# A change to a kernel

A Trainium2 kernel in raw Bass. Each change is traced through the code before it is run; then its result is given, and at the end why.

## The inputs

From the reference program:

~~~python
D_MODEL = 1024
BATCH = 1
SEQ = 256
DEPTH = 1
D_MIX = D_MODEL
CONV_WIDTH = D_MIX // 2
CONV_GROUPS = 8
CONV_K = 3
GLA_WIDTH = D_MIX - CONV_WIDTH
GLA_HEADS = 4
GLA_DV = GLA_WIDTH // GLA_HEADS
GLA_DK = GLA_DV // 2
GLA_RANK = 16
GLA_NORMALIZER = 16.0
GLA_CHUNK = 64
N_EXPERTS = 32
TOP_K = 4
D_FF = D_MODEL
SWIGLU_LIMIT = 7.0
SWIGLU_ALPHA = 1.702
MOE_BLOCK = 256
RMS_EPS = 1e-5
D_IN = 3 * CONV_WIDTH + 2 * GLA_HEADS * GLA_DK + 2 * GLA_WIDTH + GLA_RANK
kernel_name = "hybrid_conv_gla_moe_block"
_drawn_inputs = setup_inputs
def setup_inputs(seed: int = 0) -> dict:
    key = jax.random.key(seed)
    ks = jax.random.split(key, 17)
    f32 = jnp.float32
    def nrm(k, shape, scale):
        return jax.random.normal(k, shape, f32) * scale
    return {
        "x": nrm(ks[0], (BATCH, SEQ, D_MODEL), 1.0),
        "norm_mix_g": 1.0 + nrm(ks[1], (DEPTH, D_MODEL), 0.02),
        "w_in": nrm(ks[2], (DEPTH, D_MODEL, D_IN), D_MODEL ** -0.5),
        "conv_w": nrm(ks[3], (DEPTH, CONV_K, CONV_WIDTH), CONV_K ** -0.5),
        "w_gk_up": nrm(ks[4], (DEPTH, GLA_RANK, GLA_HEADS * GLA_DK), GLA_RANK ** -0.5),
        "b_gk_up": nrm(ks[5], (DEPTH, GLA_HEADS * GLA_DK), 0.1),
        "gla_norm_g": 1.0 + nrm(ks[6], (DEPTH, GLA_DV), 0.02),
        "w_out": nrm(ks[7], (DEPTH, D_MIX, D_MODEL), D_MIX ** -0.5),
        "norm_ffn_g": 1.0 + nrm(ks[8], (DEPTH, D_MODEL), 0.02),
        "w_router": nrm(ks[9], (DEPTH, D_MODEL, N_EXPERTS), D_MODEL ** -0.5),
        "b_router": nrm(ks[10], (DEPTH, N_EXPERTS), 0.01),
        "w_gate_up": nrm(ks[11], (DEPTH, N_EXPERTS, D_MODEL, 2 * D_FF), D_MODEL ** -0.5),
        "b_gate_up": nrm(ks[12], (DEPTH, N_EXPERTS, 2 * D_FF), 0.02),
        "w_down": nrm(ks[13], (DEPTH, N_EXPERTS, D_FF, D_MODEL), D_FF ** -0.5),
        "b_down": nrm(ks[14], (DEPTH, N_EXPERTS, D_MODEL), 0.02),
        "norm_final_g": 1.0 + nrm(ks[15], (D_MODEL,), 0.02),
    }
def setup_inputs(seed=0):
    import zlib
    import numpy as np
    out = dict(_drawn_inputs(seed))
    spreads = {}
    factors = {'gla_norm_g': 3.248,
     'b_router': 2.917,
     'b_gate_up': 6.225,
     'b_down': 7.204,
     'norm_final_g': 2.868}
    for name, (base, spread) in spreads.items():
        noise = np.random.default_rng([zlib.crc32(name.encode()), seed]).standard_normal(out[name].shape)
        drawn = base * np.exp(spread * noise) if base else spread * noise
        out[name] = jnp.asarray(drawn.astype(out[name].dtype))
    for name, factor in factors.items():
        out[name] = (out[name] * factor).astype(out[name].dtype)
    return out
~~~

## The kernel

This version passes the check below. Parts that the changes do not touch are left out, as marked.

~~~python
import numpy as np
import concourse.bass as bass
from concourse import mybir
from contextlib import ExitStack
P = 128
D = 1024
T = 256
TT = T // P
KT = D // P
CONV = 512
CT = CONV // P
TAPS = 3
# ... lines 13 to 15 left out
PAIRS = HEADS // 2
CH = 64
# ... lines 18 to 21 left out
E = 32
# ... lines 23 to 31 left out
SPLITS = P // E
assert SPLITS == 4
COL_BGK, COL_GLA, COL_CONV, COL_FFN = 0, 2, 3, 3 + TAPS * CT
NCOLS = COL_FFN + KT
FIRST_KS = ((0, 1), (1, 2), (2, 4), (4, KT))
GPAD = 64
CHUNK = 4096
SLOT_BYTES = 4 * CHUNK
RING = 12
# ... lines 41 to 43 left out
QK, VV, GG, UU, CC, BB, WO = range(7)
BLOCKED = (GG, UU, CC, BB)
PRODUCTS, SUMS, PARTS, QUADS = 7, 4, 4, 4
ITEM_CHUNKS = 6
HALF = 512
FREE = 11
ORDER = (FREE, 2, 3, 4, 5, 6, 7, 8, 9, 0, 1, 10)
IN_PARTS = {10: 2, 12: 4, 13: 2, 14: 2, 15: 2, 16: 2, 17: 2}
QUARTER = 256
# ... lines 53 to 62 left out
def mix_slot(m):
    return m % MIX_SLOTS
# ... lines 65 to 68 left out
LOAD_ORDER = load_order()
# ... lines 70 to 79 left out
        self.first, self.odd = first, odd
# ... lines 81 to 108 left out
def build(nc, x, x_cols, cols_in, w_qk, w_in, w_gk_down, w_gk_up, w_out, w_router, b_router, w_expert, b_gate_up, w_down_last, b_down, norm_final_g, out):
# ... lines 110 to 114 left out
    AX = mybir.AxisListType
# ... lines 116 to 119 left out
    with ctx:
        def sem(name):
            return ctx.enter_context(nc.semaphore(name))
        def at(name, shape, offset, dt=f32):
            return nc.alloc_sbuf_tensor_at(name, shape, dt, offset=LOW + offset)
        def row(names, offset, limit):
            made = []
            for name, shape, dt in names:
                made.append(at(name, shape, offset, dt))
                offset += -(-4 * int(np.prod(shape[1:])) // 32) * 32
            assert offset <= limit, (names[0][0], offset, limit)
            return made
        def slot_at(i):
            return KEPT + ORDER.index(i) * SLOT_BYTES
# ... lines 134 to 136 left out
        ring = [ring_pair[ORDER.index(i) // 2][:, ORDER.index(i) % 2 * CHUNK:(ORDER.index(i) % 2 + 1) * CHUNK] for i in range(RING)]
        xs = at("x_sb", [P, TT, D], 0)
        y_t = at("y_t", [P, KT, T], 8192)
# ... lines 140 to 145 left out
        (p_t, bdn, gates_t, bias_t, ident, ones, before, slot1, gates, rank1, chosen, table,
         cols, ss, ss3, rest, root, var, lnv, rstd, tmp2, eps_c, one_c, n_items, cnt, more, block_c, boff_c, exp_c, place, extra1,
         hot, n_f, lmax, four, ngt, ssh, minus_half) = row((
# ... lines 149 to 152 left out
             ("cols", [P, NCOLS], f32), ("ss", [P, TT], f32),
             ("ss3", [P, 3], f32), ("rest", [P, 2], f32), ("root", [P, TT], f32), ("var", [P, TT], f32), ("lnv", [P, TT], f32), ("rstd", [P, TT], f32), ("tmp2", [P, TT], f32),
             ("eps_c", [P, 1], f32), ("one_c", [P, 1], f32), ("n_items", [1, 2], i32), ("cnt", [E, 1], f32),
             ("more", [E, BLOCKS - 1], f32), ("block_c", [E, BLOCKS - 1], f32), ("boff_c", [E, BLOCKS - 1], f32),
             ("exp_c", [E, 1], f32), ("place", [E, BLOCKS - 1], f32), ("extra1", [E, EXTRA], f32),
             ("hot", [E, BLOCKS - 1, EXTRA], f32), ("n_f", [1, BLOCKS - 1], f32),
             ("lmax", [P, TT, 8], f32), ("four", [P, TT, 8], f32), ("ngt", [P, TT], f32), ("ssh", [P, 2, TT], f32), ("minus_half", [P, 1], f32)), 20480, KEPT)
        before_at = 20480 + 4 * 1024 + 2048 + 2 * 512
# ... lines 161 to 169 stand in the diff
            ("reset", [P, PAIRS * NCH, CH], f32), ("wgk", [P, KT, QUAD], f32), ("gkl", [P, T], f32)),
            slot_at(6), slot_end(6))
        qk, k_dec, q_dec, e_pos, k_row, wgu = row((
# ... lines 173 to 180 stand in the diff
        v_row, state, sc = row((
            ("v_row", [P, TT, HEADS * DV], f32), ("state", [P, NCH - 1, PAIRS, 2, DV], f32),
            ("sc", [P, TT, HEADS, P], f32)), slot_at(8), slot_end(8))
# ... lines 184 to 195 stand in the diff
        g_bc = at("g_bc", [P, D], slot_at(SPARE[0]) + 8192)
        slot1x = at("slot1x", [P, BLOCKS, P], slot_at(SPARE[0]) + 12288)
        act_last = at("act_last", [P, F // P, SLOTS], slot_at(SPARE[0]) + 14336)
        x_t_last = at("x_t_last", [P, KT, SLOTS], slot_at(SPARE[1]))
        p_t_last = at("p_t_last", [P, T], slot_at(SPARE[1]) + 2048)
# ... lines 201 to 206 left out
        bank = [ctx.enter_context(nc.psum_tensor(f"bank{i}", [P, 512], f32)) for i in range(4)]
# ... lines 208 to 215 left out
        s_late = sem("router_weights_loaded")
        s_bias = sem("expert_biases_loaded")
        s_gfin = sem("g_final_loaded")
        s_slot = [sem(f"slot{i}_loaded") for i in range(RING)]
# ... lines 220 to 225 left out
        s_ss = sem("squares_summed")
# ... lines 227 to 232 left out
        s_wr = sem("router_weights_scaled")
        s_h = sem("h_ready")
        s_tr = sem("transposed")
        s_trA = sem("transposed_kept_act")
# ... lines 237 to 243 left out
        s_prod = sem("block_product_ready")
# ... lines 245 to 248 left out
        s_quad = sem("quadrant_ready")
# ... lines 250 to 262 left out
        s_o = sem("o_ready")
        s_osq = sem("o_squared")
        s_ms = sem("o_mean_ready")
        s_or = sem("o_rsqrt_ready")
# ... lines 267 to 272 stand in the diff
        s_partk = sem("partial_logits_kept")
        s_id4 = sem("stacked_identity_ready")
        s_lg = sem("logits_ready")
        s_lgk = sem("logits_less_max")
# ... lines 277 to 322 left out
        s_fin = sem("out_ready_dve")
        s_fin1 = sem("out_ready_act")
        s_slot1x = sem("slot_table_ready")
        s_out = sem("out_stored")
# ... lines 327 to 334 stand in the diff
            return ring[mix_slot(c)][:, :].rearrange("p (k n) -> p k n", k=k)
        def w_block(c, m, half):
# ... lines 337 to 344 stand in the diff
        block = ctx.enter_context(nc.Block())
        @block.sync
        def _(sp):
            for i, (k0, k1) in enumerate(FIRST_KS):
                c = slice(GPAD + k0 * T if i else 0, GPAD + k1 * T)
                src = x_cols[P * c.start:P * c.stop].rearrange("(p n) -> p n", p=P)
                sp.dma_start(g_h[:, c], src).then_inc(s_xc[i], 16)
            sp.dma_start(wgk[:, :, :], w_gk_down.rearrange("p (k r) -> p k r", k=KT)).then_inc(s_small, 16)
            sp.dma_start(wgu[:, :, :], w_gk_up.rearrange("r (a p) -> r a p", p=P)).then_inc(s_small, 16)
            for t in range(TT):
                sp.dma_start(xs[:, t, :], x_v[:, t, :]).then_inc(s_x[t], 16)
            for c in range(1, MIX_CHUNKS):
                if c == MIX_SLOTS:
                    sp.dma_start(ring[FREE][:, :], w_expert[0, 0][:, 0:CHUNK]).then_inc(s_slot[FREE], 16)
                if c >= MIX_SLOTS:
                    sp.wait_ge(s_pj, PROJ.index((c - MIX_SLOTS, 1)) + 1)
                src = w_in[c - 1] if c < WO else w_out[c - WO]
                if c == VV:
                    h = slice(0, CHUNK // 2)
                    sp.dma_start(ring[mix_slot(VV)][:, h], src[:, h]).then_inc(s_v0, 16)
                    h = slice(CHUNK // 2, CHUNK)
                    sp.dma_start(ring[mix_slot(VV)][:, h], src[:, h]).then_inc(s_slot[mix_slot(VV)], 16)
                    continue
                sp.dma_start(ring[mix_slot(c)][:, :], src).then_inc(s_slot[mix_slot(c)], 16)
            def load(it, j, e, c=slice(0, CHUNK)):
                at_c = slice(j % 2 * CHUNK + c.start, j % 2 * CHUNK + c.stop)
                if isinstance(e, int):
                    src = w_expert[e, j // 2][:, at_c]
                else:
                    src = w_expert[ds(e, 1), j // 2, :, at_c].rearrange("e p n -> p (e n)")
                sp.dma_start(ring[expert_slot(it, j)][:, c], src).then_inc(s_slot[expert_slot(it, j)], 16)
            def load_loop():
                with sp.Fori(LOOP_FROM, LOOP_TO, 2) as first:
                    for odd in range(2):
                        for i in range(ITEM_CHUNKS // 2):
                            sp.wait_ge(s_used, first * ITEM_CHUNKS + (odd * ITEM_CHUNKS + 2 * i + 1 - RING + 1))
# ... lines 381 to 387 stand in the diff
                        load_loop()
                    continue
                if g > 0:
                    if g < 5:
                        sp.wait_ge(s_prod, PRODUCTS * g)
                    elif g == 5:
# ... lines 394 to 410 stand in the diff
                        sp.wait_ge(s_used, g - RING + 1)
                    if g in IN_PARTS:
                        parts = IN_PARTS[g]
# ... lines 414 to 420 stand in the diff
                                sp.wait_ge(s_quarter, p + 1)
                            else:
                                sp.wait_ge(s_half, g - RING)
                            load(it, j, it, slice(p * CHUNK // parts, (p + 1) * CHUNK // parts))
                    elif (it, j) in PIECES:
                        ends = PIECES[it, j]
                        for p in range(len(ends) - 1):
                            c = slice(ends[p], ends[p + 1])
                            at_c = slice(j % 2 * CHUNK + ends[p], j % 2 * CHUNK + ends[p + 1])
                            src = w_down_last[j - 4][:, c] if (it, j // 4) == (E - 1, 1) else w_expert[it, j // 2][:, at_c]
                            sp.dma_start(ring[expert_slot(it, j)][:, c], src).then_inc(s_piece[it, j][p], 16)
# ... lines 432 to 501 left out
        def _(act_e):
            act_e.preload_act_table_set("natural_log_exp_and_others")
            for i, (k0, k1) in enumerate(FIRST_KS):
                c = slice(k0 * HALF, k1 * HALF)
                src = w_qk[P * c.start:P * c.stop].rearrange("(p n) -> p n", p=P)
                act_e.dma_start(ring[mix_slot(QK)][:, c], src).then_inc(s_qk[i], 16)
            act_e.dma_start(cols[:, :], cols_in).then_inc(s_cols, 16)
            act_e.wait_ge(s_const, 1)
            def square_sum(t, junk):
                act_e.activation(junk, xs[:, t, :], ACT.Square, accum_out=ss[:, t:t + 1]).then_inc(s_ss, 1)
# ... lines 512 to 522 left out
            for t in range(TT):
                act_e.wait_ge(s_ss, t + 1)
                rsqrt(t, ss[:, t:t + 1], eps_c[:, 0:1])
            act_e.dma_start(wr[:, :, :], w_router.rearrange("p (k n) -> p k n", k=KT)).then_inc(s_late, 16)
            act_e.dma_start(br_bc[:, :], b_router.partition_broadcast(P)[:, 0, :]).then_inc(s_late, 16)
# ... lines 528 to 547 left out
            def keep_part(c, p, product, src):
                act_e.wait_ge(s_prod, PRODUCTS * c + product)
                act_e.copy(parts_of[:, p, :, :], src).then_inc(s_part, 1)
            def keep_parts(c):
                act_e.wait_ge(s_quad, QUADS * c)
# ... lines 553 to 558 left out
            act_e.wait_ge(s_quad, QUADS)
            act_e.activation(sil[:, :, :], g_t[:, :, :], ACT.Sigmoid).then_inc(s_sg, 1)
# ... lines 561 to 567 left out
            for i in range(2):
                act_e.wait_ge(s_ms, i + 1)
                o = o_r[:, 2 * i:2 * i + 2, :]
# ... lines 571 to 573 left out
                act_e.activation(o, o, ACT.Exp, scale=-0.5).then_inc(s_or, 1)
            keep_parts(3)
            def keep_x2(n, t, k0, k1, dst_bank):
                act_e.wait_ge(s_tr, n + 1)
                c0 = k0 % 4 * P
# ... lines 579 to 598 stand in the diff
            rsqrt(1, ss3[:, 2:3], rest[:, 0:1])
            act_e.wait_ge(s_lgk, 1)
            act_e.activation(ex[:, :, :], ex[:, :, :], ACT.Exp).then_inc(s_le, 1)
            for f in range(2):
                act_e.wait_ge(s_xg, 1)
# ... lines 604 to 608 left out
            def keep_p_t(it):
                act_e.wait_ge(s_pt, it + 1)
                act_e.copy(p_t_of(it)[:, :], bank[3][:, 0:T]).then_inc(s_ptk, 1)
# ... lines 612 to 683 left out
            def scale(t, c0, c1):
                act_e.activation(y_out[:, t, c0:c1], y_out[:, t, c0:c1], ACT.Copy, scale=rstd[:, t:t + 1]).then_inc(s_fin1, 1)
# ... lines 686 to 692 left out
        def _(dve):
# ... lines 694 to 699 left out
            def rstd_of(t, total, plus):
                c = slice(t, t + 1)
                dve.tensor_scalar(var[:, c], total, -0.5 / D, plus, ALU.mult, ALU.add).then_inc(s_rstd, 1)
                dve.wait_ge(s_rs, made[0] // 3 + 1)
                dve.wait_ge(s_rstd, made[0] + 1)
                dve.scalar_tensor_tensor(out=tmp2[:, c], in0=root[:, c], scalar=root[:, c], in1=var[:, c],
                                         op0=ALU.mult, op1=ALU.mult).then_inc(s_rstd, 1)
# ... lines 707 to 753 left out
            def quadrant(c, m, t, product, src, part):
                dst = quad_of((g_t, u_t, u_pad[:, :, TAPS - 1:], y_t)[c], m, t)
# ... lines 756 to 760 left out
                ins.then_inc(s_quad, 1)
# ... lines 762 to 791 left out
            dve.tensor_tensor(gk_c, lb_c[:, :, CH - 1:CH].broadcast_to([P, PAIRS * NCH, CH]), lb_c,
                              ALU.subtract).then_inc(s_cs, 1)
            dve.wait_ge(s_pkd, 3)
            dve.wait_ge(s_ex, 1)
            dve.scalar_tensor_tensor(out=q_dec[:, :, :], in0=qk[:, 0, :, :], scalar=DK ** -0.5, in1=e_pos[:, :, :],
                                     op0=ALU.mult, op1=ALU.mult).then_inc(s_dec, 1)
            dve.wait_ge(s_ex, 2)
            dve.tensor_tensor(k_dec[:, :, 0, :], qk[:, 1, :, :], e_neg[:, :, :], ALU.mult).then_inc(s_dec, 1)
            dve.wait_ge(s_ex, 3)
            dve.tensor_tensor(k_rem[:, :, :], qk[:, 1, :, :], e_rem[:, :, :], ALU.mult).then_inc(s_dec, 1)
# ... lines 802 to 806 left out
            dve.tensor_tensor(h_sums[:, 0, :, :], h_block(0, 1), h_block(0, 0), ALU.subtract).then_inc(s_ts, 1)
            dve.tensor_tensor(h_sums[:, 1, :, :], h_block(1, 1), h_block(0, 1), ALU.subtract).then_inc(s_ts, 1)
            sum_2(0)
            dve.wait_ge(s_ts, 1)
            dve.tensor_tensor(h_sums[:, 2, :, :], h_block(1, 1), h_sums[:, 0, :, :], ALU.subtract).then_inc(s_ts, 1)
            dve.wait_ge(s_ts, 3)
            dve.tensor_tensor(h_sums[:, 3, :, :], h_block(1, 0), h_sums[:, 2, :, :], ALU.subtract).then_inc(s_ts, 1)
# ... lines 814 to 822 left out
            def keep_scores(b):
                dve.wait_ge(s_sc, b + 1)
                src = bank[5 + b][:, :].rearrange("p (a t c) -> p t a c", a=PAIRS, t=TT)
                for c in range(2):
                    r = slice(CH * c, CH * (c + 1))
                    dve.tensor_copy(sc[r, :, b:HEADS:2, r], src[r, :, :, r]).then_inc(s_sck, 1)
            for n in range(NCH - 1):
                dve.wait_ge(s_kv, n + 1)
                kv = bank[(6, 7, 4)[n]][:, :].rearrange("p (a b v) -> p a b v", a=PAIRS, b=2)
                for b in range(2):
# ... lines 833 to 835 left out
                    else:
                        for a in range(PAIRS):
                            last = (n + 1) * CH - 1
# ... lines 839 to 850 left out
            dve.wait_ge(s_quad, QUADS)
            dve.scalar_tensor_tensor(out=sil[:, :, :], in0=sil[:, :, :], scalar=cols[:, COL_GLA:COL_GLA + 1], in1=g_t[:, :, :],
                                     op0=ALU.mult, op1=ALU.mult).then_inc(s_sil, 1)
# ... lines 854 to 857 left out
            def convolve(i):
                for j in range(TAPS):
                    for c in range(2 * i, 2 * i + 2):
                        w = cols[:, COL_CONV + j * CT + c:COL_CONV + j * CT + c + 1]
                        src = u_pad[:, c, j:j + T]
                        if j == 0:
                            ins = dve.tensor_scalar(conv[:, c, :], src, w, None, ALU.mult)
                        else:
# ... lines 866 to 871 stand in the diff
            quad_11(2)
            sum_1(3)
            sum_3(3)
            quad_22(2)
            quad_21(2)
            dve.wait_ge(s_quad, 2 * QUADS + 3)
            convolve(1)
            quad_12(2)
            dve.wait_ge(s_quad, 2 * QUADS + 4)
# ... lines 881 to 884 left out
            for i in range(2):
                r = slice(2 * i, 2 * i + 2)
                dve.wait_ge(s_or, i + 1)
                link(dve.tensor_tensor(o_r[:, r, :], bank[(7, 4)[i]][:, :].rearrange("p (a t) -> p a t", a=2),
# ... lines 889 to 903 stand in the diff
            def choose(t):
                link(dve.scalar_tensor_tensor(out=lg[:, t, :], in0=bank[4][:, t * E:(t + 1) * E], scalar=rstd[:, t:t + 1],
                                              in1=br_bc[:, :], op0=ALU.mult, op1=ALU.add))
                link(dve.max(out=lmax[:, t, :], in_=lg[:, t, :]))
                link(dve.tensor_copy(four[:, t, 0:TOP], lmax[:, t, 0:TOP]))
                link(dve.match_replace(out=left[:, t, :], in_to_replace=four[:, t, :], in_values=lg[:, t, :], imm_value=-BIG))
                dve.tensor_tensor(chosen[:, t, :], left[:, t, :], lg[:, t, :], ALU.not_equal).then_inc(s_cho, 1)
            def rank_and_place(t):
                dve.wait_ge(s_rk, t + 1)
                link(dve.scalar_tensor_tensor(out=rank1[:, t, :], in0=bank[5][:, t * E:(t + 1) * E], scalar=1.0,
                                              in1=chosen[:, t, :], op0=ALU.add, op1=ALU.mult))
# ... lines 915 to 928 stand in the diff
            link(dve.tensor_tensor(rest[:, 1:2], ss3[:, 0:1], ss3[:, 1:2], ALU.add))
# ... lines 930 to 936 stand in the diff
            rstd_of(1, ss3[:, 2:3], rest[:, 1:2])
            dve.wait_ge(s_lg, 2)
            choose(1)
            rank_and_place(1)
            link(dve.tensor_tensor(ex[:, :, :], lg[:, :, :], lmax[:, :, 0:1].broadcast_to([P, TT, E]), ALU.subtract))
            dve.sem_inc(s_lgk, 1)
            dve.wait_ge(s_le, 1)
            link(dve.tensor_tensor(ex[:, :, :], ex[:, :, :], chosen[:, :, :], ALU.mult))
            link(dve.tensor_reduce(ngt[:, :], ex[:, :, :], AX.X, ALU.add))
            link(dve.reciprocal(ngt[:, :], ngt[:, :]))
            dve.tensor_tensor(gates[:, :, :], ex[:, :, :],
                              ngt[:, :].rearrange("p (t a) -> p t a", a=1).broadcast_to([P, TT, E]), ALU.mult).then_inc(s_gtk, 1)
# ... lines 949 to 958 left out
            def keep_turned(it):
                dve.wait_ge(s_xT, it + 1)
                g = cols[:, COL_FFN:COL_FFN + KT].rearrange("p (a f s) -> p a f s", a=2, s=1)
                dve.tensor_tensor(x_t_of(it)[:, :, :].rearrange("p (a f) s -> p a f s", a=2),
                                  bank[3][:, :].rearrange("p (f a s) -> p a f s", f=4, a=2),
                                  g.broadcast_to([P, 2, 4, SLOTS]), ALU.mult).then_inc(s_xt, 1)
            dve.tensor_copy(gates4[:, :, :, :], gates[:, :, :].rearrange("p t (a e) -> p t a e", a=1)
                            .broadcast_to([P, TT, SPLITS, E])).then_inc(s_gtk, 1)
            for i in range(2):
                dve.wait_ge((s_xT_a, s_xT)[i], 1)
                f = slice(2 * i, 2 * i + 2)
                dve.tensor_tensor(x_t[:, :, :].rearrange("p (a f) s -> p a f s", a=2)[:, :, f, :],
                                  bank[(2, 4)[i]][:, 0:256].rearrange("p (f a s) -> p a f s", f=2, a=2),
                                  cols[:, COL_FFN:COL_FFN + KT].rearrange("p (a f s) -> p a f s", a=2, s=1)[:, :, f, :]
                                  .broadcast_to([P, 2, 2, SLOTS]), ALU.mult).then_inc((s_xt_a, s_xt)[i], 1)
            place_gates(0, slot1[:, :])
            dve.wait_ge(s_gt, 1)
            dve.tensor_copy(gates_t[:, :, :], bank[6][:, 0:T].rearrange("e (t p) -> e t p", t=TT)).then_inc(s_gtk, 1)
# ... lines 977 to 979 left out
            dve.wait_ge(s_bias, 16 * (1 + SPLITS))
            def place_extras():
                dve.wait_ge(s_pref, 1)
                link(dve.tensor_reduce(n_f[0:1, 0:1], bank[3][0:1, 64:64 + BLOCKS - 1], AX.X, ALU.add))
                dve.tensor_scalar(n_items[0:1, 0:1], n_f[0:1, 0:1], float(E), None, ALU.add).then_inc(s_items, 1)
# ... lines 985 to 999 left out
            def activate_half(it, e, h):
# ... lines 1001 to 1003 left out
                dve.tensor_tensor(gu_b[:, :, :, :],
                                  bank[2][:, :].rearrange("p (f a s) -> p a f s", a=2, f=4),
                                  bias_t[:, :, 4 * h:4 * h + 4, ds(e, 1)]
                                  .broadcast_to([P, 2, 4, SLOTS]), ALU.add).then_inc(s_gur, 1)
# ... lines 1008 to 1012 left out
                dve.scalar_tensor_tensor(out=gu_b[:, 1, :, :], in0=gu_b[:, 1, :, :], scalar=1.0,
                                         in1=gu_b[:, 0, :, :], op0=ALU.add, op1=ALU.mult).then_inc(s_um, 1)
                dve.wait_ge(s_sig, it * 2 + (h + 1))
                dve.wait_ge(s_um, it * 2 + (h + 1))
                dve.tensor_tensor(act_of(it)[:, 4 * h:4 * h + 4, :], act_of(it)[:, 4 * h:4 * h + 4, :], gu_b[:, 1, :, :],
                                  ALU.mult).then_inc(s_av, 1)
# ... lines 1019 to 1088 left out
            for nn in range(2):
                c0 = nn * HALF + QUARTER
# ... lines 1091 to 1093 left out
        def _(pe):
            mm = nc.tensor.matmul
# ... lines 1096 to 1125 left out
            def project_blocked(c):
# ... lines 1127 to 1160 left out
                elif c == 3:
                    pe.wait_ge(s_slot[mix_slot(WO)], 16)
# ... lines 1163 to 1171 left out
            for i, (k0, k1) in enumerate(FIRST_KS):
# ... lines 1173 to 1175 left out
                else:
                    project_qk((0, 1), range(k0, k1)).then_inc(s_pj, 1)
                    project_qk((2, 3), range(k0, k1)).then_inc(s_pj, 1)
# ... lines 1179 to 1212 left out
            for b in range(2):
# ... lines 1214 to 1216 left out
                for a in range(PAIRS):
                    for t in range(TT):
                        for c in range(2):
                            c0 = (a * TT + t) * P + c * CH
# ... lines 1221 to 1226 left out
            for b in range(2):
                for a in range(PAIRS):
                    for t in range(TT):
                        h = 2 * a + b
                        c0 = a * T + t * P
                        mm(bank[(7, 4)[b]][:, c0:c0 + P], v_row[:, t, h * DV:(h + 1) * DV], sc[:, t, h, :],
                           start=a == 0 and t == 0, stop=False, skip_group_check=True)
            for a in range(PAIRS):
                for n in range(1, NCH):
                    for b in range(2):
                        r = slice(DK * b, DK * (b + 1))
                        c0 = a * T + n * CH
# ... lines 1239 to 1243 left out
            for i in range(2):
                pe.wait_ge(s_osq, i + 1)
                mm(bank[5 + i][:, :], ones[:, :], o_sq[:, 2 * i:2 * i + 2, :].rearrange("p a t -> p (a t)"),
                   start=True, stop=True).then_inc(s_ms, 1)
            project_blocked(3)
            pe.wait_ge(s_ygla, 2)
# ... lines 1250 to 1274 stand in the diff
                ins.then_inc(s_tr, 1)
            def logits(t, k0, k1):
                for k in range(k0, k1):
                    ins = mm(bank[4][:, t * E:(t + 1) * E], h_t[:, k, t * P:(t + 1) * P], wr_g[:, k, :],
                             start=k == 0, stop=k == KT - 1)
                if k1 == KT:
                    ins.then_inc(s_lg, 1)
# ... lines 1282 to 1288 left out
            def sum_parts():
                pe.wait_ge(s_partk, 1)
                mm(bank[4][:, 0:E], parts_sb[:, :], ident4[:, :], start=True, stop=True).then_inc(s_lg, 1)
            def gather(ts=range(TT)):
                for t in ts:
                    for a in range(2):
                        ins = mm(bank[3][a * SLOTS:(a + 1) * SLOTS, :], p_row[:, t, :], xs[:, t, a * HALF:(a + 1) * HALF],
                                 start=t == 0, stop=t == TT - 1)
# ... lines 1297 to 1330 stand in the diff
            pe.wait_ge(s_p0, 1)
            mm(bank[5][:, E:2 * E], ones[:, :], chosen[:, 0, :], start=True, stop=False)
            gather([0])
            pe.wait_ge(s_cho, 2)
            mm(bank[5][:, E:2 * E], before[:, :], chosen[:, 1, :], start=False, stop=True).then_inc(s_rk, 1)
            for t in range(TT):
                ins = mm(bank[7][0:E, 256:257], chosen[:, t, :], ones[:, 0:1], start=t == 0, stop=t == TT - 1)
# ... lines 1338 to 1361 left out
            def count_extras():
# ... lines 1363 to 1365 left out
                mm(bank[3][0:1, 64:64 + nb], ones[0:E, 0:1], more[:, :], start=True, stop=True).then_inc(s_pref, 1)
# ... lines 1367 to 1374 left out
            def start_sums():
                pe.wait_ge(s_gtk, 3)
                pe.wait_ge(s_bias, 16 * (1 + SPLITS))
# ... lines 1378 to 1382 left out
            def gate_up(it, j, ks):
# ... lines 1384 to 1386 left out
                if 0 in ks and not in_pieces:
                    pe.wait_ge(s_slot[signal_slot(it, j)], expert_loaded(it, j))
# ... lines 1389 to 1403 left out
            def down(it, j, ks):
                w = weights(it, j)
                in_pieces = isinstance(it, int) and (it, j) in PIECES
                if 0 in ks and not in_pieces:
                    pe.wait_ge(s_slot[signal_slot(it, j)], expert_loaded(it, j))
# ... lines 1409 to 1440 left out
            def scatter(it):
                pe.wait_ge(s_z, number(it) + 1)
                first = isinstance(it, int) and it == 0
# ... lines 1444 to 1581 left out
def _lay_out(inputs):
# ... lines 1583 to 1586 left out
    qk = w[:, :, col0[QK]:col0[QK] + 512].reshape(P, CHUNK)
# ... lines 1588 to 1590 left out
    first = [np.concatenate([g_mix, columns[:, 0:FIRST_KS[0][1] * T]], axis=1)]
# ... lines 1592 to 1603 left out
    last = np.asarray(inputs["w_down"])[0, E - 1].reshape(KT, P, 2, 2, QUARTER)
# ... lines 1605 to 1627 left out
~~~

## The check

Each version is built for the chip and then run in the instruction-level simulator with its race detector on. The run must end, and the outputs must be finite and agree with the reference within bounds. A version can fail by a data race, a semaphore race, a deadlock, NaN or inf, wrong values, a read of memory that it has not written, or a refusal by the build. The simulator fills memory that was never written with NaN and refuses most reads of bytes that still belong to an earlier tile. The race detector takes semaphore waits and drains, with what follows from them, as order. Queue order serves between TensorE's matmuls and transposes, except in the row-tile case below; on another engine it does not order a compute instruction's write after an earlier compute instruction's read, whatever the distance. It also counts as data races, when nothing orders them, two engines on one PSUM bank and 32-partition quadrant, reads included; two matmuls from different row tiles of one tiling mode into one bank and quadrant; and two Pool instructions in which different Q7 cores both read or both write the same 16 partitions, the cores being counted from each operand's start partition. A wait on an engine's compute instruction covers its earlier compute instructions. Most reads of SBUF or PSUM bytes last written under another tensor's name are refused, padding included.

## Change 1, to the kernel above

~~~diff
--- before.py
+++ after.py
@@ -161,9 +161,9 @@
         table_at = before_at + 2 * 512 + 3 * 256
         g8 = at("g8", [KT, P], before_at)
         table_f = at("table_f", [1, 2 * TABLE], table_at)
-        br_bc, lg, left, ex = row((
-            ("br_bc", [P, E], f32), ("lg", [P, TT, E], f32), ("left", [P, TT, E], f32),
-            ("ex", [P, TT, E], f32)), 18432, 20480)
+        br_bc = at("br_bc", [P, E], before_at + 2 * 512)
+        lg, left, ex = row((("lg", [P, TT, E], f32), ("left", [P, TT, E], f32), ("ex", [P, TT, E], f32)), 18432, 20480)
+        out_sum = at("out_sum", [P, 4, 2 * P], 16384)
         gk, la, lb, e_neg, e_rem, k_rem, reset, wgk, gkl = row((
             ("gk", [P, PAIRS, T], f32), ("la", [P, PAIRS, T], f32), ("lb", [P, PAIRS, T], f32),
             ("e_neg", [P, PAIRS, T], f32), ("e_rem", [P, PAIRS, T], f32), ("k_rem", [P, PAIRS, T], f32),
@@ -173,8 +173,6 @@
             ("qk", [P, 2, PAIRS, T], f32), ("k_dec", [P, PAIRS, 2, T], f32), ("q_dec", [P, PAIRS, T], f32),
             ("e_pos", [P, PAIRS, T], f32), ("k_row", [P, TT, PAIRS * P], f32), ("wgu", [P, PAIRS, P], f32)),
             slot_at(7), slot_end(7))
-        o_r = qk[:, :, :, :].rearrange("p a b t -> p (a b) t")
-        o_sq = k_dec[:, :, :, :].rearrange("p a b t -> p (a b) t")
         h_sums = at("h_sums", [P, 4, 4, P], slot_at(6))
         parts_of = at("parts_of", [P, PARTS, 2, P], slot_at(6) + 8192)
         w_sum = at("w_sum", [P, 4, 2 * P], slot_at(6) + 12288)
@@ -184,12 +182,15 @@
         g_t, sil, conv, u_t = row((
             ("g_t", [P, HEADS, T], f32), ("sil", [P, HEADS, T], f32), ("conv", [P, CT, T], f32),
             ("u_t", [P, CT, T], f32)), slot_at(9), slot_end(9))
+        o_r = g_t
+        o_sq = y_t[:, 0:CT, :]
         junk = at("junk", [P, D], slot_at(9))
         diag = at("diag", [P, TT, P], slot_at(9) + 2 * 4096)
         g_h, u_pad, wr, wr_g, bc, parts_sb, ident4 = row((
             ("g_h", [P, GPAD + KT * T], f32), ("u_pad", [P, CT, T + TAPS - 1], f32), ("wr", [P, KT, E], f32),
             ("wr_g", [P, KT, E], f32), ("bc", [P, T], f32), ("parts_sb", [P, P], f32),
             ("ident4", [P, E], f32)), slot_at(10), slot_end(10))
+        y_sums = at("y_sums", [P, 2, 4, P], slot_at(10) + 4 * (GPAD + KT * T))
         g_mix = g_h[:, 0:KT]
         h_t = g_h[:, GPAD:GPAD + KT * T].rearrange("p (k t) -> p k t", k=KT)
         y_out = at("y_out", [P, TT, D], slot_at(SPARE[0]))
@@ -267,6 +268,9 @@
         s_sg = sem("sigmoid_of_g_ready")
         s_sil = sem("silu_ready")
         s_ygla = sem("y_gla_ready")
+        s_ys = sem("y_sum_ready")
+        s_wsum = sem("out_weight_sum_ready")
+        s_xo = sem("out_product_added")
         s_op = sem("out_projected")
         s_x2 = sem("x2_ready")
         s_parts = sem("partial_logits_ready")
@@ -327,8 +331,8 @@
         s_dve = sem("dve_step")
         s_pool = sem("pool_step")
         PROJ = [(QK, 0), (QK, 1), ("gk", 0), (VV, 0), (VV, 1)]
-        OUT_BANK = (5, 6, 1, 2, 7)
-        TURN_BANK = ((0, 3), (0, 6))
+        OUT_BANK = (1, 2, 7)
+        TURN_BANK = ((0, 3), (5, 6))
         def two_tiles(n):
             return bank[n % 4][:, :].rearrange("p (a t) -> p a t", a=2)
         def chunk_view(c, k):
@@ -337,8 +341,15 @@
             return chunk_view(BLOCKED[c], KT)[:, 4 * half:4 * half + 4, 2 * P * m:2 * P * (m + 1)]
         def h_block(half, t):
             return h_t[:, 4 * half:4 * half + 4, t * P:(t + 1) * P]
+        def out_block(m, half):
+            k = slice(0, CT) if half else slice(CT, KT)
+            return ring[mix_slot(WO)][:, :].rearrange("p (q k c) -> p q k c", q=2, k=KT)[:, m, k, :]
+        def y_block(half, t):
+            k = slice(0, CT) if half else slice(CT, KT)
+            return y_t[:, k, t * P:(t + 1) * P]
         def quad_of(x, m, t):
             return x[:, 2 * m:2 * m + 2, t * P:(t + 1) * P]
+        out_a, out_b, out_c, out_d = (bank[i][:, 0:2 * P] for i in (5, 6, 7, 4))
         acc_a, acc_b, acc_c, acc_d = (bank[i][:, 0:2 * P].rearrange("p (a t) -> p a t", a=2) for i in (1, 2, 3, 0))
         def weights(it, j):
             return ring[expert_slot(it, j)][:, :].rearrange("p (k a n) -> p k a n", k=4, a=2)
@@ -381,7 +392,7 @@
                             sp.dma_start(ring_pair[odd * ITEM_CHUNKS // 2 + i][:, :],
                                          w_expert[ds(first + odd, 1), i].rearrange("e p n -> p (e n)")).then_inc(
                                              s_slot[signal_slot(InLoop(first, odd), 2 * i)], 16)
-            for g in [0, 1, 2, 7, 3, 4, 5, 6] + list(range(8, len(LOAD_ORDER))):
+            for g in [0, 1, 2, 6, 7, 3, 4, 5] + list(range(8, len(LOAD_ORDER))):
                 it, j = LOAD_ORDER[g]
                 if it in PAIRED:
                     if g == LOOP_FROM * ITEM_CHUNKS:
@@ -394,17 +405,15 @@
                         sp.wait_ge(s_quad, QUADS * len(BLOCKED))
                     elif g == 6:
                         sp.wait_ge(s_o, 2)
-                        sp.wait_ge(s_ms, 2)
-                        sp.wait_ge(s_ygla, 2)
                     elif g == 7:
                         sp.wait_ge(s_o, 2)
                     elif g == 8:
                         sp.wait_ge(s_ygla, 2)
                         sp.wait_ge(s_quad, QUADS * len(BLOCKED))
                     elif g == 9:
-                        sp.wait_ge(s_op, 3)
+                        sp.wait_ge(s_prod, PRODUCTS * (len(BLOCKED) + 1))
                     elif g == 10:
-                        sp.wait_ge(s_op, 4)
+                        sp.wait_ge(s_op, 2)
                     elif g == 11:
                         sp.wait_ge(s_lg, 2)
                     elif g not in IN_PARTS:
@@ -414,7 +423,7 @@
                         for p in range(parts):
                             if g == 10:
                                 if p == 1:
-                                    sp.wait_ge(s_op, 5)
+                                    sp.wait_ge(s_op, 3)
                             elif p == parts - 1:
                                 sp.wait_ge(s_used, g - RING + 1)
                             elif g == RING:
@@ -579,20 +588,22 @@
                 act_e.copy(h_t[:, k0:k1, t * P:(t + 1) * P],
                            dst_bank[:, c0:c0 + (k1 - k0) * P].rearrange("p (a t) -> p a t", t=P)).then_inc(s_trA, 1)
             def square_part(i, c0, c1, junk):
-                act_e.wait_ge(s_x2, 2 + i + 1)
                 act_e.activation(junk, xs[:, 1, c0:c1], ACT.Square, accum_out=ss3[:, i:i + 1]).then_inc(s_ss, 1)
-            act_e.wait_ge(s_x2, 2)
-            square_sum(0, h_t[:, :, P:T])
-            act_e.wait_ge(s_ss, TT + 1)
+            keep_x2(0, 0, 0, 4, bank[0])
+            keep_x2(1, 1, 0, 4, bank[5])
+            act_e.wait_ge(s_xo, 9)
+            square_part(0, 0, 512, h_t[:, 4:8, P:T])
+            act_e.wait_ge(s_x2, 1)
+            square_sum(0, out_sum[:, :, :].rearrange("p k n -> p (k n)"))
+            act_e.wait_ge(s_ss, TT + 2)
             rsqrt(0, ss[:, 0:1], eps_c[:, 0:1])
-            keep_x2(0, 0, 0, 4, bank[0])
-            keep_x2(1, 0, 4, 8, bank[3])
+            keep_x2(2, 0, 4, 8, bank[3])
             act_e.wait_ge(s_parts, 1)
             act_e.copy(parts_sb[:, :], bank[4][:, P:2 * P]).then_inc(s_partk, 1)
-            square_part(0, 0, 512, h_t[:, 4:8, P:T])
-            keep_x2(2, 1, 0, 4, bank[0])
+            act_e.wait_ge(s_x2, 2)
             square_part(1, 512, 768, p_t[:, :])
             keep_x2(3, 1, 4, 6, bank[6])
+            act_e.wait_ge(s_x2, 3)
             square_part(2, 768, 1024, p_t[:, :])
             act_e.wait_ge(s_rest, 1)
             act_e.wait_ge(s_ss, TT + 4)
@@ -866,6 +877,14 @@
                             ins = dve.scalar_tensor_tensor(out=conv[:, c, :], in0=src, scalar=w, in1=conv[:, c, :],
                                                            op0=ALU.mult, op1=ALU.add)
                     link(ins)
+            dve.wait_ge(s_late, 16 * 2)
+            dve.tensor_tensor(wr_g[:, :, :], wr[:, :, :],
+                              cols[:, COL_FFN:COL_FFN + KT].rearrange("p (k a) -> p k a", a=1).broadcast_to([P, KT, E]),
+                              ALU.mult).then_inc(s_wr, 1)
+            dve.tensor_reduce(ident4[:, :], ident[:, :].rearrange("p (c e) -> p e c", c=SPLITS), AX.X, ALU.add).then_inc(s_id4, 1)
+            dve.wait_ge(s_slot[mix_slot(WO)], 16)
+            dve.tensor_tensor(out_sum[:, :, :], out_block(1, 0), out_block(1, 1), ALU.add).then_inc(s_wsum, 1)
+            dve.tensor_tensor(out_block(1, 0), out_block(0, 0), out_block(1, 0), ALU.subtract).then_inc(s_wsum, 1)
             sum_2(2)
             sum_4(2)
             dve.wait_ge(s_quad, 2 * QUADS)
@@ -889,15 +908,48 @@
                                        o_r[:, r, :], ALU.mult))
                 dve.tensor_tensor(y_t[:, CT + i:KT:2, :], o_r[:, r, :], sil[:, i:HEADS:2, :],
                                   ALU.mult).then_inc(s_ygla, 1)
+            dve.wait_ge(s_ygla, 2)
+            dve.tensor_tensor(y_sums[:, 0, :, :], y_block(0, 1), y_block(0, 0), ALU.subtract).then_inc(s_ys, 1)
             quad_11(3)
             quad_22(3)
             quad_21(3)
             quad_12(3)
-            dve.wait_ge(s_late, 16 * 2)
-            dve.tensor_tensor(wr_g[:, :, :], wr[:, :, :],
-                              cols[:, COL_FFN:COL_FFN + KT].rearrange("p (k a) -> p k a", a=1).broadcast_to([P, KT, E]),
-                              ALU.mult).then_inc(s_wr, 1)
-            dve.tensor_reduce(ident4[:, :], ident[:, :].rearrange("p (c e) -> p e c", c=SPLITS), AX.X, ALU.add).then_inc(s_id4, 1)
+            LAST_BLOCK = PRODUCTS * len(BLOCKED)
+            dve.wait_ge(s_quad, QUADS * len(BLOCKED))
+            dve.tensor_tensor(h_block(0, 1), y_block(1, 1), y_block(0, 1), ALU.subtract).then_inc(s_ys, 1)
+            dve.wait_ge(s_ys, 1)
+            dve.tensor_tensor(y_sums[:, 1, :, :], y_block(1, 1), y_sums[:, 0, :, :], ALU.subtract).then_inc(s_ys, 1)
+            dve.wait_ge(s_ys, 3)
+            dve.wait_ge(s_prod, LAST_BLOCK)
+            dve.tensor_tensor(h_block(1, 1), y_block(1, 0), y_sums[:, 1, :, :], ALU.subtract).then_inc(s_ys, 1)
+            def add_product(m, t, src):
+                c = slice(2 * P * m, 2 * P * (m + 1))
+                dve.tensor_tensor(xs[:, t, c], xs[:, t, c], src, ALU.add).then_inc(s_xo, 1)
+            dve.wait_ge(s_prod, LAST_BLOCK + 1)
+            add_product(0, 0, out_a)
+            dve.wait_ge(s_wsum, 1)
+            dve.tensor_tensor(out_block(0, 0), out_sum[:, :, :], out_block(0, 0), ALU.subtract).then_inc(s_wsum, 1)
+            dve.wait_ge(s_prod, LAST_BLOCK + 2)
+            add_product(1, 1, out_c)
+            dve.wait_ge(s_prod, LAST_BLOCK + 3)
+            dve.wait_ge(s_wsum, 3)
+            dve.tensor_tensor(out_block(0, 1), out_block(0, 1), out_block(0, 0), ALU.subtract).then_inc(s_wsum, 1)
+            dve.wait_ge(s_xo, 1)
+            add_product(0, 0, out_b)
+            dve.wait_ge(s_prod, LAST_BLOCK + 4)
+            dve.wait_ge(s_xo, 2)
+            add_product(1, 1, out_d)
+            dve.wait_ge(s_prod, LAST_BLOCK + 5)
+            add_product(0, 1, out_a)
+            add_product(1, 0, out_a)
+            dve.wait_ge(s_xo, 4)
+            add_product(1, 1, out_a)
+            dve.wait_ge(s_prod, LAST_BLOCK + 6)
+            dve.wait_ge(s_xo, 6)
+            add_product(1, 0, out_d)
+            dve.wait_ge(s_prod, LAST_BLOCK + 7)
+            dve.wait_ge(s_xo, 5)
+            add_product(0, 1, out_c)
             def add_out(n, t, c0, c1, src):
                 dve.wait_ge(s_op, n + 1)
                 dve.tensor_tensor(xs[:, t, c0:c1], xs[:, t, c0:c1], src, ALU.add).then_inc(s_x2, 1)
@@ -915,14 +967,12 @@
                 dve.tensor_scalar(p_row[:, t, :], slot1[:, 0:SLOTS], rank1[:, t, 0:1], rstd[:, t:t + 1],
                                   ALU.is_equal, ALU.mult).then_inc(s_p0, 1)
             dve.memset(four[:, :, TOP:8], BIG)
-            add_out(0, 0, 0, 512, bank[OUT_BANK[0]][:, :])
-            add_out(1, 0, 512, 1024, bank[OUT_BANK[1]][:, :])
-            dve.wait_ge(s_ss, TT + 1)
+            add_out(0, 0, 512, 1024, bank[OUT_BANK[0]][:, :])
+            dve.wait_ge(s_ss, TT + 2)
             rstd_of(0, ss[:, 0:1], -0.5 * EPS)
-            add_out(2, 1, 0, 512, bank[OUT_BANK[2]][:, :])
+            add_out(1, 1, 512, 768, bank[OUT_BANK[1]][:, 0:256])
             dve.wait_ge(s_lg, 1)
             choose(0)
-            add_out(3, 1, 512, 768, bank[OUT_BANK[3]][:, 0:256])
             dve.wait_ge(s_const, 3)
             rank_and_place(0)
             dve.wait_ge(s_ss, TT + 3)
@@ -930,7 +980,7 @@
             link(dve.tensor_scalar(rest[:, 0:1], rest[:, 1:2], 1.0 / D, EPS, ALU.mult, ALU.add))
             dve.tensor_scalar(rest[:, 1:2], rest[:, 0:1], -0.5, None, ALU.mult).then_inc(s_rest, 1)
             dve.wait_ge(s_rest, 1)
-            add_out(4, 1, 768, 1024, bank[OUT_BANK[4]][:, 0:256])
+            add_out(2, 1, 768, 1024, bank[OUT_BANK[2]][:, 0:256])
             dve.wait_ge(s_tr, 5)
             dve.tensor_copy(h_t[:, 6:8, P:T], bank[6][:, 2 * P:4 * P].rearrange("p (a t) -> p a t", a=2)).then_inc(s_trD, 1)
             dve.wait_ge(s_ss, TT + 4)
@@ -1250,25 +1300,41 @@
             def idle(n):
                 for _ in range(n):
                     mm(bank[1][:, 0:P], ones[:, :], before[:, :], start=True, stop=True)
-            def out_project(t, n, q, js, last):
-                w = ring[mix_slot(WO + n)][:, :].rearrange("p (q k c) -> p q k c", q=2, k=KT)[:, q, :, :]
-                if (t, n, q) == (0, 1, 0):
+            def multiply_rows(acc, y, w, first, last):
+                for k in range(CT):
+                    ins = mm(acc, y[:, k, :], w[:, k, :], start=first and k == 0, stop=last and k == CT - 1, skip_group_check=True)
+                ins.then_inc(s_prod, 1)
+            def out_project_blocked():
+                multiply_rows(out_a, y_block(0, 0), out_block(0, 0), True, False)
+                pe.wait_ge(s_wsum, 1)
+                pe.wait_ge(s_ys, 1)
+                multiply_rows(out_c, y_sums[:, 0, :, :], out_sum, True, False)
+                pe.wait_ge(s_quad, QUADS * 3 + 3)
+                multiply_rows(out_b, y_block(1, 0), out_block(0, 1), True, True)
+                pe.wait_ge(s_wsum, 2)
+                pe.wait_ge(s_ys, 2)
+                multiply_rows(out_d, h_block(0, 1), out_block(1, 0), True, False)
+                pe.wait_ge(s_ys, 3)
+                pe.wait_ge(s_wsum, 3)
+                pe.wait_ge(s_xo, 1)
+                multiply_rows(out_a, y_sums[:, 1, :, :], out_block(0, 0), False, True)
+                pe.wait_ge(s_ys, 4)
+                pe.wait_ge(s_xo, 4)
+                multiply_rows(out_d, h_block(1, 1), out_block(1, 1), False, True)
+                pe.wait_ge(s_quad, QUADS * 4)
+                pe.wait_ge(s_wsum, 4)
+                multiply_rows(out_c, y_block(1, 1), out_block(0, 1), False, True)
+            def out_project(t, q, js):
+                w = ring[mix_slot(WO + 1)][:, :].rearrange("p (q k c) -> p q k c", q=2, k=KT)[:, q, :, :]
+                if (t, q) == (0, 0) and 0 in js:
                     pe.wait_ge(s_slot[mix_slot(WO + 1)], 16 * 2)
-                ks = list(range(CT, KT)) + list(range(CT))
-                for j in js:
-                    k = ks[j]
-                    if t == 0 and n == 0 and k in (0, 2):
-                        pe.wait_ge(s_quad, QUADS * 3 + k + 1)
-                    if t == 1 and n == 0 and k == 0:
-                        pe.wait_ge(s_quad, QUADS * 4)
-                    dst = bank[OUT_BANK[4 if (t, n, q) == (1, 1, 1) else 2 * t + n]]
-                    c0 = 0 if (t, n) == (1, 1) else 256 * q
-                    ins = mm(dst[:, c0:c0 + 256], y_t[:, k, t * P:(t + 1) * P], w[:, k, :],
-                             start=j == 0, stop=j == KT - 1)
-                if last:
+                dst = bank[OUT_BANK[t + q if t else 0]]
+                c0 = 0 if t else 256 * q
+                for k in js:
+                    ins = mm(dst[:, c0:c0 + 256], y_t[:, k, t * P:(t + 1) * P], w[:, k, :], start=k == 0, stop=k == KT - 1)
+                if KT - 1 in js and (t, q) != (0, 0):
                     ins.then_inc(s_op, 1)
-            def transpose_x(t, k0, k1, ready):
-                pe.wait_ge(s_x2, ready)
+            def transpose_x(t, k0, k1):
                 for k in range(k0, k1):
                     ins = nc.tensor.transpose(bank[TURN_BANK[t][k // 4]][:, k % 4 * P:(k % 4 + 1) * P],
                                               xs[:, t, k * P:(k + 1) * P], ident[:, :])
@@ -1297,34 +1363,36 @@
                 if TT - 1 in ts:
                     ins.then_inc(s_xg, 1)
             every = range(KT)
-            out_project(0, 0, 0, every, False)
-            out_project(0, 0, 1, every, True)
-            out_project(0, 1, 0, every, False)
-            out_project(0, 1, 1, every, True)
-            out_project(1, 0, 0, every, False)
-            transpose_x(0, 0, 4, 1)
-            transpose_x(0, 4, 8, 2)
-            out_project(1, 0, 1, range(KT // 2), False)
+            out_project_blocked()
+            out_project(0, 0, range(4))
+            pe.wait_ge(s_xo, 8)
+            transpose_x(0, 0, 4)
+            out_project(0, 0, range(4, KT))
+            pe.wait_ge(s_xo, 9)
+            transpose_x(1, 0, 4)
+            out_project(0, 1, every)
+            out_project(1, 0, range(4))
+            pe.wait_ge(s_x2, 1)
+            transpose_x(0, 4, 8)
+            out_project(1, 0, range(4, KT))
             pe.wait_ge(s_wr, 1)
-            out_project(1, 0, 1, range(KT // 2, KT), True)
-            pe.wait_ge(s_trA, 2)
+            pe.wait_ge(s_trA, 3)
             logits_in_parts()
             pe.wait_ge(s_id4, 1)
-            out_project(1, 1, 0, range(0, 3), False)
+            out_project(1, 1, range(3))
             sum_parts()
-            out_project(1, 1, 0, range(3, KT), True)
+            pe.wait_ge(s_x2, 2)
+            transpose_x(1, 4, 6)
+            logits(1, 0, 4)
+            out_project(1, 1, range(3, 6))
             pe.wait_ge(s_const, 3)
-            transpose_x(1, 0, 4, 3)
             pe.wait_ge(s_cho, 1)
             mm(bank[5][:, 0:E], before[:, :], chosen[:, 0, :], start=True, stop=True).then_inc(s_rk, 1)
-            pe.wait_ge(s_trA, 3)
-            logits(1, 0, 4)
-            out_project(1, 1, 1, range(0, 4), False)
-            transpose_x(1, 4, 6, 4)
-            out_project(1, 1, 1, range(4, KT), True)
+            out_project(1, 1, range(6, KT))
             pe.wait_ge(s_trA, 4)
             logits(1, 4, 6)
-            transpose_x(1, 6, 8, 5)
+            pe.wait_ge(s_x2, 3)
+            transpose_x(1, 6, 8)
             idle(2)
             pe.wait_ge(s_trD, 1)
             logits(1, 6, 8)
~~~

### Trace

1. The hunks in order.
- `br_bc` moves to `before_at + 1024`; `lg, left, ex` stay in 18432..20480; `out_sum` is new at 16384.
- `o_r` becomes `g_t`, `o_sq` becomes `y_t[:, 0:CT, :]`, and `y_sums` is new in slot 10 after `g_h`.
- Semaphores `s_ys`, `s_wsum`, `s_xo` are added. `OUT_BANK` is (1, 2, 7) and `TURN_BANK` is ((0, 3), (5, 6)).
- `out_block`, `y_block` and `out_a..out_d` (banks 5, 6, 7, 4) are added.
- SP: load 6 moves before 7, and the waits of g = 6, 9, 10 change.
- ACT: the squares and `keep_x2` are reordered.
- DVE: `wr_g`/`ident4` move earlier, then come weight sums, y sums, nine `add_product` calls and renumbered `add_out`.
- PE: seven products replace the direct `n == 0` projection, and the rest is renumbered.

2. Does the algebra hold? Let A11, A21 be `y_block(0, 0)` and `y_block(0, 1)`, and A12, A22 be `y_block(1, 0)` and `y_block(1, 1)`. Let B11, B12 be `out_block(0, 0)` and `out_block(1, 0)`, and B21, B22 be `out_block(0, 1)` and `out_block(1, 1)`.
- M1 = A11·B11 and M2 = (A21−A11)(B12+B22).
- M3 = A12·B21 and M4 = (A22−A21)(B11−B12).
- M5 = (A22−A21+A11)(B12+B22−B11).
- M6 = (A12−A22+A21−A11)·B22.
- M7 = A22(B21−B12−B22+B11).

Row tile 0, columns 0:256 receive M1+M3, which is right. Row tile 1, columns 256:512 receive M2+M4+(M1+M5) = A21·B12+A22·B22. Row tile 0, columns 256:512 receive (M1+M5)+(M4+M6) = A11·B12+A12·B22. Row tile 1, columns 0:256 receive (M1+M5)+(M2+M7) = A21·B11+A22·B21. All four are correct.

3. `s_xo` by hand. The adds as (m, t, src) are 1 (0,0,a), 2 (1,1,c), 3 (0,0,b), 4 (1,1,d), 5 (0,1,a), 6 (1,0,a), 7 (1,1,a), 8 (1,0,d), 9 (0,1,c). The repeats on one piece of `xs` wait: add 3 for 1, add 4 for 2, add 7 for 4, add 8 for 6, add 9 for 5. PE's first half of tile 0 waits 8 and tile 1 waits 9, which cover adds 6/8 and 7/9. This closes.

4. PSUM. M1 starts bank 5, DVE reads it after `s_prod` 29, and M5 adds after `pe.wait_ge(s_xo, 1)`. M6 into bank 4 waits `s_xo` 4, which also covers the read of bank 7 before M7. No other start falls in banks 5, 7 or 4 between the two halves of each group, so the written bits stay set. The Trainium skill permits a synchronised read in the middle of a group. The transpose into bank 5 waits `s_xo` 9. M1 itself follows `pe.wait_ge(s_ygla, 2)`, behind which DVE waited for both `s_or`. No bank conflict appears.

5. Can the waits lock? DVE waits 28 products, then 29 for M1. M2 needs `s_wsum` 1 and `s_ys` 1, both issued earlier. M4 needs `s_ys` 2, which waits only for the quadrants. M5 needs `s_wsum` 3, issued after product 29. M6 needs `s_xo` 4, issued after product 32 and `s_wsum` 4. M7 needs `s_wsum` 4, issued after product 31. No cycle.

6. Weight block in place, ordered against PE. M1 reads `out_block(0, 0)`; the overwrite follows `s_prod` 29. M3 reads `out_block(0, 1)`; its overwrite follows `s_prod` 31. These close.

7. Weight block in place, ordered within DVE. The first two instructions are:
`dve.tensor_tensor(out_sum[:, :, :], out_block(1, 0), out_block(1, 1), ALU.add).then_inc(s_wsum, 1)`
`dve.tensor_tensor(out_block(1, 0), out_block(0, 0), out_block(1, 0), ALU.subtract).then_inc(s_wsum, 1)`
The first reads `out_block(1, 0)`: q = 1, k 4..7, elements 3072..4095 of the slot. The second writes those same 1024 elements per partition. Does a wait stand between them? The lines are adjacent, neither is wrapped in `link`, and the only wait nearby is `dve.wait_ge(s_slot[mix_slot(WO)], 16)` in front of both. An increment on the first orders nothing unless someone waits for it. The first DVE wait on `s_wsum` comes much later, at `dve.wait_ge(s_wsum, 1)`. The check says that queue order off TensorE does not order a write after an earlier read, whatever the distance. So this pair is an unordered read and write of the same bytes. It is not conditional on data or on timing against another engine.

8. Could the pipeline flush serve? The Trainium skill's VectorE page calls DRAIN a start-to-start gap and not a data-visibility fence. The hardware flush is also not an explicit drain instruction, and the detector takes only waits and drains. The suspicion stays.

9. The third weight instruction writes `out_block(0, 0)`, which the second one read. Between them stands `dve.wait_ge(s_quad, 2 * QUADS + 3)`, met only by DVE quadrant copies issued after the second, and a wait on an instruction covers the earlier ones. That pair is ordered. The fourth reads the third's result after `s_wsum` 3.

10. y sums. `y_sums` covers 8448..12544 of slot 10, over `u_pad` (4128 bytes). The last `u_pad` readers printed are in `convolve(1)`, ending in `link`, with quadrant waits after. `h_block(0, 1)` is written after all 16 quadrants, and `h_block(1, 1)` after product 28. `y_sums[:, 1]` is written before its readers wait `s_ys` 3. This closes.

11. Reused names. ACT's junk write over `out_sum` waits `s_x2` 1, after all nine adds, so M2 and the third weight instruction are past. `lg` is written after DVE's `s_ss` TT+2, which covers that junk write. `h_t[:, 4:8, P:T]` as junk follows `s_xo` 9, hence M6. `s_ss` counts run TT+1 (`ss3[0]`), TT+2 (`ss`), TT+3 (`ss3[1]`), TT+4 (`ss3[2]`), matching the waiters. The sizes of the buffers around `br_bc` are left out. Some of the writers of the aliased `o_r`/`o_sq` on ACT are left out too.

12. Weighing. The algebra, the PSUM groups and the cross-engine order all close. The pair in step 7 is unordered on every schedule and is met before the new products run. In-order elementwise execution would likely still give right numbers, so the detector should be what stops the run. The forecast is a data race on `out_block(1, 0)` between two consecutive VectorE instructions.

Verdict before the run: it fails with a data race (chance of passing: 12 in 100).

### Result

The version failed with a data race.

~~~text
PsumBankConflict: PSUM bank conflict (core 0): DVE READ(y0) and the earlier PE WRITE(y0) both use PSUM bank 4, partitions 0-31, and nothing orders them: the earlier instruction is PE instruction #428 and engine DVE is only synchronized with PE instructions through #422.
Prior Instruction I-2246 :  PE Matmult out=[dt.float32@y0_set+32:[[1024, 128], [1, 32]]] in=[dt.float32@wr_g_141_set+96:[[256, 128], [1, 32]], dt.float32@g_h_138_set+960:[[2112, 128], [1, 128]]] start_tensor_calc=False stop_tensor_calc=False tile_size=(128, 128) tile_position=(0, 0) 
Current Instruction I-1166 : DVE TensorScalarPtr wait:S[logits_ready]>=1 out=[dt.float32@lg_107_set:[[64, 128], [1, 32]]] in=[dt.float32@y0_set:[[1024, 128], [1, 32]], dt.float32@rstd_85_set:[[2, 128], [1, 1]], dt.float32@br_bc_106_set:[[32, 128], [1, 32]]] op0=AluOpType.mult reverse0=False op1=AluOpType.add reverse1=False apply_transpose=False is_tensor_scalar_addr=False is_scalar_tensor_tensor=True is_tensor_tensor_scan=False negate_second_output=False  update:S[dve_step]++1
~~~

## Trying a fix

The message names DVE's read of bank 4 in `choose(0)`, which waits only for `logits_ready` 1, and PE's #428. That matmul writes columns 32:64 from `wr_g` offset 96, so it is k = 3 of `logits(1, 0, 4)`. DVE knows PE through #422, the `sum_parts` matmul; two transposes and four matmuls lead to #428. The change moved `logits(1, 0, 4)` in front of `pe.wait_ge(s_cho, 1)`, while `s_x2` 2 is reached before `choose(0)` reads. Step 4 did not follow bank 4 this far. The repair can put all tile 1 logits after that read; the old place behind `s_cho` 1 does it without a new semaphore. Step 7's unordered read and write of `out_block(1, 0)` is not in the message, but gets its missing wait too.

~~~diff
--- before.py
+++ after.py
@@ -885,4 +885,5 @@
             dve.wait_ge(s_slot[mix_slot(WO)], 16)
             dve.tensor_tensor(out_sum[:, :, :], out_block(1, 0), out_block(1, 1), ALU.add).then_inc(s_wsum, 1)
+            dve.wait_ge(s_wsum, 1)
             dve.tensor_tensor(out_block(1, 0), out_block(0, 0), out_block(1, 0), ALU.subtract).then_inc(s_wsum, 1)
             sum_2(2)
@@ -1384,9 +1385,9 @@
             pe.wait_ge(s_x2, 2)
             transpose_x(1, 4, 6)
-            logits(1, 0, 4)
             out_project(1, 1, range(3, 6))
             pe.wait_ge(s_const, 3)
             pe.wait_ge(s_cho, 1)
             mm(bank[5][:, 0:E], before[:, :], chosen[:, 0, :], start=True, stop=True).then_inc(s_rk, 1)
+            logits(1, 0, 4)
             out_project(1, 1, range(6, KT))
             pe.wait_ge(s_trA, 4)
~~~

`s_cho` 1 comes after DVE's read of bank 4, so every tile 1 logits matmul now follows it. `choose(0)` needs only `s_lg` 1, `s_op` 2 and ACT's squares, none of which needs those logits, so no cycle arises. The added wait counts the instruction just in front of it. Left-out lines and reused memory after `choose(0)` may still hide a fault that this stop concealed, but the printed counts and banks agree. Chance of passing: 80 in 100.

The patched version passed the check.

The run confirms that bank 4 is now ordered and that no further fault stops the check; a chip was not run. The move cures the fault and gives up the overlap of `logits(1, 0, 4)` with `choose(0)`. Raising `pe.wait_ge(s_cho, 1)` above that call would do too. The added `s_wsum` wait was not tested alone: the check's rule on a write after an earlier read asks for it, but no run shows that the check stops without it. "needs only" in the forecast omits `s_rs`, for which `rstd_of(0, ...)` waits.

## Why change 1 failed

The deciding rule stands in the check and on the Trainium skill's PSUM page: two engines may not use one bank and 32-partition quadrant unless ordered, disjoint columns included. Before the change, `pe.wait_ge(s_cho, 1)` stood in front of every logits call of tile 1. By that page a chip is harmed too if the accesses overlap: `PSUM_COLLISION`, status 1004, with wrong data for the reader. A chip was not run.

The trace in hindsight. The verdict was right, its cause wrong: step 7 decided it, on `out_block(1, 0)`.

Step 7, "an unordered read and write of the same bytes", was taken for what stops the run. VectorE issues that pair before `choose(0)`, yet the run reported bank 4. The patched version puts a wait there, so its pass does not show whether the pair alone would have failed.

Step 4, "No bank conflict appears": it followed bank 4 only through the products, and missed `logits(1, 0, 4)` against `choose(0)`.

Step 12, "the cross-engine order all close": the reported pair is PE against VectorE.

Step 11's doubts on left-out lines gave no failure in the patched version. Steps 2 and 3, the algebra and the `s_xo` counts, hold, as do the recounted `s_ss` values.

To carry over. When a change reorders TensorE work, list for each moved matmul every other engine's read or write of the same PSUM bank and quadrant, disjoint columns included, and find the wait that orders the two: one by PE on that access, or one by the other engine on the matmul.
